# A change to a kernel

A Trainium2 kernel in raw Bass. Each change is traced through the code before it is run; then its result is given, and at the end why.

## The inputs

From the reference program:

~~~python
D_MODEL = 1024
BATCH = 1
SEQ = 256
DEPTH = 1
DEC_BATCH = 1
DEC_SEQ = 256
PAST_LEN = 128
PLE_DIM = 256
EPS = 1e-6
CONV_K = 4
SSD_HEADS = 16
SSD_HEAD_DIM = 64
SSD_INNER = SSD_HEADS * SSD_HEAD_DIM
SSD_GROUPS = 4
SSD_STATE = 128
SSD_XBC = SSD_INNER + 2 * SSD_GROUPS * SSD_STATE
SSD_CHUNK = 128
GDN_HEADS = 8
GDN_HEAD_DIM = 128
GDN_INNER = GDN_HEADS * GDN_HEAD_DIM
GDN_CHUNK = 64
PEER_HEADS = 8
PEER_KEYS = 128
PEER_EXPERTS = PEER_KEYS * PEER_KEYS
PEER_QDIM = 256
PEER_TOPK = 16
PEER_BLOCK = 128
IN_SIZES = (SSD_INNER, SSD_XBC, 2 * SSD_HEADS, 3 * GDN_INNER, GDN_INNER, 2 * GDN_HEADS, 2 * GDN_HEADS, D_MODEL, D_MODEL)
IN_COLS = sum(IN_SIZES)
IN_SPLITS = tuple(int(s) for s in np.cumsum(IN_SIZES)[:-1])
kernel_name = 'hybrid_bissd_bigdn_peer_encoder'
~~~

The reference program's inputs, by name, type and shape:

~~~text
x_prompt: float32 [1, 256, 1024]
x_sample: float32 [1, 256, 1024]
p_prompt: float32 [1, 1, 256, 256]
p_sample: float32 [1, 1, 256, 256]
norm_mix: float32 [1, 1024]
w_in: float32 [1, 1024, 9280]
ssd_conv_w: float32 [1, 4, 2048]
ssd_conv_b: float32 [1, 2048]
ssd_a_log: float32 [1, 2, 16]
ssd_dt_bias: float32 [1, 2, 16]
ssd_d: float32 [1, 16]
ssd_norm: float32 [1, 1024]
w_ssd_out: float32 [1, 1024, 1024]
gdn_conv_w: float32 [1, 4, 3072]
gdn_a_log: float32 [1, 2, 8]
gdn_dt_bias: float32 [1, 2, 8]
gdn_norm: float32 [1, 128]
w_gdn_out: float32 [1, 1024, 1024]
w_out: float32 [1, 1024, 1024]
norm_ffn: float32 [1, 1024]
peer_query: float32 [1, 1024, 2048]
peer_keys: float32 [1, 8, 2, 128, 128]
expert_u: float32 [1, 16384, 1024]
expert_v: float32 [1, 16384, 1024]
norm_ple: float32 [1, 1024]
w_ple_gate: float32 [1, 1024, 1024]
w_ple_proj: float32 [1, 256, 1024]
norm_final: float32 [1024]
~~~

## The kernel

This version passes the check below. Parts that the changes do not touch are left out, as marked.

~~~python
import collections
import numpy as np
import concourse.bass as bass
from concourse import mybir
from concourse.alu_op_type import AluOpType as ALU
ACT = mybir.ActivationFunctionType
AX = mybir.AxisListType
F32 = mybir.dt.float32
F32R = mybir.dt.float32r
U32 = mybir.dt.uint32
P = 128
SEQS = 2
L = 256
T = SEQS * L
TT = T // P
TS = L // P
D = 1024
KT = D // P
PLE = 256
EPS = 1e-6
SSD_H, SSD_P, SSD_G, SSD_N = 16, 64, 4, 128
SSD_R = SSD_H // SSD_G
GDN_H, GDN_D = 8, 128
PEER_H, PEER_K, TOPK = 8, 128, 16
NHZ = 2 * PEER_H
HK = PEER_H * TOPK
CW = 512
N_CONV = (SSD_H * SSD_P + 2 * SSD_G * SSD_N + 3 * GDN_H * GDN_D) // P
NEG = -3.0e38
DENSE = 3
# ... lines 31 to 38 left out
COL_SSDN = COL_PLE + KT
COL_GDNN = COL_SSDN + KT
# ... lines 41 to 54 left out
class Steps:
    def __init__(self, eng, sem):
        self.eng, self.sem, self.base, self.k, self.i, self.per = eng, sem, 0, 0, None, 0
# ... lines 58 to 71 left out
class Region:
    def __init__(self, nc, start, end):
        self.nc, self.at, self.end = nc, start, end
    def take(self, name, shape, dt=F32):
        size = 4 * int(np.prod(shape[1:]))
        size += -size % 32
        assert self.at + size <= self.end, (name, self.at + size - self.end)
        t = self.nc.alloc_sbuf_tensor_at(f"{name}_sb", shape, dt, offset=self.at)
        self.at += size
        return t
def bits32(x):
    return x.bitcast(F32)
class M:
    pass
KB = 1024
AT_XT, AT_OG, AT_CH, AT_WORK, AT_END = 57.25, 73.25, 89.25, 169.25, 222.5
AT_SCORES = 57.25
KB_DOWN = 56
# ... lines 90 to 93 left out
def build(nc, ins, outs):
    m = M()
    m.ins, m.outs, m.sems = ins, outs, []
    base = nc.sbuf_base + -nc.sbuf_base % 64
    def sem(name):
        m.sems.append(nc.alloc_semaphore(name=name))
        return m.sems[-1]
    def region(start, end):
        return Region(nc, base + int(start * KB), base + int(end * KB))
    m.sem, m.region = sem, region
    m.held = {e.engine: nc.alloc_semaphore(name=n) for e, n in ((nc.scalar, "act_passed_a_wait"), (nc.gpsimd, "pool_passed_a_wait"), (nc.vector, "dve_passed_a_wait"))}
    r = region(0, AT_XT)
    m.sq = r.take("squares", [P, len(SQUARES), P])
# ... lines 107 to 111 left out
    m.h_region = lambda: Region(nc, h_at, h_at + 16 * KB)
# ... lines 113 to 118 left out
    m.ps = nc.alloc_psum_tensor("ps", [P, 8, CW], F32)
    m.gate_pre = nc.dram_tensor("gate_pre", (SIDE, P, T), F32, kind="Internal").ap()
    m.sum_rows = nc.dram_tensor("decay_sum_rows", (2 * SSD_H, T), F32, kind="Internal").ap()
    m.gain_row = nc.dram_tensor("ple_gain_row", (1, D), F32, kind="Internal").ap()
    m.g_dense = nc.dram_tensor("g_dense", (PEER_K, P, TD), F32, kind="Internal").ap()
# ... lines 124 to 132 left out
        last = pe.matmul(out, al, bh, start=False, stop=k == n - 1)
    return last
def sq(m, name):
    return m.sq[:, SQUARES.index(name), :]
# ... lines 137 to 143 left out
class NormT:
    def __init__(self, nc, m, region, tag, col):
        self.nc, self.m, self.col = nc, m, col
        self.xs = region.take(f"{tag}_scaled", [P, TT, D])
        (self.sq_done, self.ms_done, self.root_done, self.vec, self.scaled, self.turned, self.high_done, self.out_done) = (
            m.sem(f"{tag}_{x}") for x in ("squares_done", "mean_done", "root_done", "vector_steps", "scaled_done", "turned",
                                          "high_done", "low_done"))
    def act(self, act, ready=lambda tt: None, between=lambda: None):
# ... lines 152 to 159 left out
        for kt in range(KT):
            act.wait_ge(self.turned, kt + 1)
            act.activation(m.nh[:, kt, :], m.ps[:, kt, :], ACT.Copy,
                           scale=m.colp[:, self.col + kt:self.col + kt + 1]).then_inc(self.high_done, 1)
    def dve(self, dve):
# ... lines 165 to 172 left out
        for kt in range(KT):
            dve.wait_ge(self.high_done, kt + 1)
            dve.scalar_tensor_tensor(m.nl[:, kt, :], m.ps[:, kt, :], m.colp[:, self.col + kt:self.col + kt + 1],
                                     bits32(m.nh[:, kt, :]), ALU.mult, ALU.subtract).then_inc(self.out_done, 1)
    def pe(self, pe):
        m = self.m
        for tt in range(TT):
            pe.wait_ge(self.scaled, tt + 1)
            for kt in range(KT):
                last = pe.transpose(m.ps[:, kt, tt * P:(tt + 1) * P], self.xs[:, tt, kt * P:(kt + 1) * P], sq(m, "eye"))
                if tt == TT - 1:
                    last.then_inc(self.turned, 1)
class NormTiles(NormT):
    def act(self, act, ready=lambda tt: None, between=lambda: None):
# ... lines 187 to 200 left out
        for kt in range(KT):
            act.wait_ge(self.turned, kt + 1)
            act.activation(m.nh[:, kt, :], m.ps[:, kt, :], ACT.Copy,
                           scale=m.colp[:, self.col + kt:self.col + kt + 1]).then_inc(self.high_done, 1)
    def dve(self, dve, ready=lambda: None):
# ... lines 206 to 209 left out
        def scale(tt):
# ... lines 211 to 215 left out
        for tt in range(1, TT):
            mean(tt)
            scale(tt - 1)
        scale(TT - 1)
        ready()
        for kt in range(KT):
            dve.wait_ge(self.high_done, kt + 1)
            dve.scalar_tensor_tensor(m.nl[:, kt, :], m.ps[:, kt, :], m.colp[:, self.col + kt:self.col + kt + 1],
                                     bits32(m.nh[:, kt, :]), ALU.mult, ALU.subtract).then_inc(self.out_done, 1)
def mixer_stages(nc, m):
# ... lines 226 to 231 stand in the diff
    m.small = r.take("small", [P, TT, 64])
    m.decay = r.take("decay", [P, TT, 48])
    m.edk = r.take("gdn_decays", [P, 4, TT, 16])
    m.ned = r.take("gdn_neg_decay", [P, 2, TT, 16])
    m.sums = r.take("ssd_decay_sums", [P, TT, 2 * SSD_H])
    m.reach = r.take("ssd_reach", [P, TT, SSD_H])
    m.kept = r.take("ssd_kept", [P, TT, SSD_H])
# ... lines 239 to 243 left out
CH_X, CH_K, CH_V, CH_Q, CH_B, CH_C = 0, 8, 16, 24, 32, 36
def project_stage(nc, m):
# ... lines 246 to 248 left out
    x_in = [m.sem(f"tokens{tt}_loaded") for tt in range(TT)]
# ... lines 250 to 253 left out
    NH = GDN_H
# ... lines 255 to 280 left out
    high, low = m.sem("w_high_done"), m.sem("w_low_done")
    prod, taps0, conv, active = m.sem("channels_product"), m.sem("centre_tap"), m.sem("other_taps"), m.sem("channels_active")
    dve_s, gate_steps, act_small, dve_small = (m.sem(x) for x in ("conv_dve_steps", "small_dve_steps", "small_act", "small_dve"))
    exped, gate_out = m.sem("small_exps"), m.sem("gdn_decay_products")
    small_prod, small_out = m.sem("small_product"), m.sem("small_copied")
    small_staged, small_turned = m.sem("small_staged"), m.sem("small_turned")
    squared, summed, rooted, inverted, spread, scaled = (
# ... lines 288 to 293 stand in the diff
    HALF = KT // 2
    def laid(t):
        return t if t < CH_K else t + 16 if t < CH_V else t + 16 if t < CH_Q else t - 8 if t < CH_B else t - 24
    def tap(t, k):
        return par[:, laid(t), k:k + 1]
    def weights_of(c):
        return m.ins["w_conv"][laid(2 * c) // 2].rearrange("p (k n) -> p k n", n=CC)
    def turns_behind(t):
        for n, first in enumerate((CH_X + 6, CH_V + 6, CH_V + 14)):
# ... lines 303 to 305 left out
    def turn(g):
        n, r = divmod(g, 8)
        half, tt = divmod(r, TT)
# ... lines 309 to 321 left out
    with nc.Block() as block:
        @block.sync
        def _(sp):
            def tokens(tt):
                x = m.ins["x_prompt"] if tt < TS else m.ins["x_sample"]
                sp.dma_start(m.h[:, tt, :], x[0, (tt % TS) * P:(tt % TS + 1) * P, :]).then_inc(x_in[tt], 16)
            def load(c):
                sp.dma_start(w[:, c % 2, :, :], weights_of(c)).then_inc(w_in[c % 2], 16)
# ... lines 330 to 332 left out
            sp.dma_start(m.sq[:, 0, :], sq_src[:, 0, :]).then_inc(eye_in, 16)
            sp.dma_start(m.colp[:, :], m.ins["column_params"]).then_inc(col_in, 16)
# ... lines 335 to 339 left out
            sp.dma_start(ws[:, :, :], m.ins["w_small"].rearrange("p (k n) -> p k n", n=64)).then_inc(ws_in, 16)
            load(1)
            sp.dma_start(m.rowp[:, :], m.ins["row_params"].broadcast_to([P, ROWS])).then_inc(const_in, 16)
            sp.dma_start(m.sq[:, 1:len(SQUARES), :], sq_src[:, 1:len(SQUARES), :]).then_inc(const_in, 16)
            sp.wait_ge(part_low, 2)
            load(2)
            for c in range(3, CHUNKS):
                sp.wait_ge(low, c - 2)
                load(c)
                if c == 14:
# ... lines 350 to 355 stand in the diff
            pool.memset(strip[:, :], 0.0).then_inc(zeroed, 1)
            pool.wait_ge(zeroed, 1)
            pool.memset(strip[:, NH - 1:NH], 1.0).then_inc(made, 1)
            for h in range(2):
                ks = slice(h * HALF, (h + 1) * HALF)
                pool.wait_ge(part_high, h + 1)
                pool.tensor_tensor(wl[:, 0, ks, :], w[:, 0, ks, :], bits32(wh[:, 0, ks, :]), ALU.subtract).then_inc(part_low, 1)
            pool.wait_ge(small_high, 1)
            pool.tensor_tensor(wsl[:, :, :], ws[:, :, :], bits32(wsh[:, :, :]), ALU.subtract).then_inc(small_low, 1)
            for c in range(1, CHUNKS):
                pool.wait_ge(high, c)
                pool.tensor_tensor(wl[:, c % 2, :, :], w[:, c % 2, :, :], bits32(wh[:, c % 2, :, :]), ALU.subtract).then_inc(low, 1)
# ... lines 368 to 373 stand in the diff
                j = (t // 2) % 2
                f = slice((t % 2) * P, (t % 2 + 1) * P)
                if t >= 2 and t % 2 == 0:
                    pe.wait_ge(low, t // 2)
# ... lines 378 to 381 left out
            def first(k):
# ... lines 383 to 385 left out
            def spreads(t):
                for n in spreads_behind(t):
# ... lines 388 to 394 left out
                    for last, part in enumerate((norms_h, norms_l)):
                        ins = pe.matmul(m.ps[:, spread_bank(n), :], rows[:, n % NH, :], part[:, :], start=last == 0, stop=last == 1)
                    ins.then_inc(spread, 1)
            pe.wait_ge(eye_in, 16)
            norm.pe(pe)
            for t in range(N_CONV):
# ... lines 401 to 420 left out
                if t == DECAYS_AT:
# ... lines 422 to 424 left out
                    for n, mask in enumerate(("le", "ge", "gt", "lt")):
                        part = g[:, :, 1:3, :] if n % 2 else g[:, :, 0:3:2, :]
# ... lines 427 to 436 left out
                for g in turns_behind(t):
                    base, _, half, tt = turn(g)
# ... lines 439 to 452 left out
        def _(act):
# ... lines 454 to 472 left out
            def copies(t):
                for g in turns_behind(t):
                    if g % 2 == 0:
                        _, out, half, tt = turn(g)
                        act.wait_ge(turned, g + 1)
                        act.activation(out[:, tt, half * CW:(half + 1) * CW], m.ps[:, 6, :], ACT.Copy).then_inc(copied[0], 1)
# ... lines 479 to 481 left out
            act.activation(wsh[:, :, :], ws[:, :, :], ACT.Copy).then_inc(small_high, 1)
            for t in range(N_CONV):
                if t:
                    copies(t - 1)
                if t == 2:
                    act.wait_ge(small_prod, 1)
                    act.activation(small_t[:, :], m.ps[0:64, 6, :], ACT.Copy).then_inc(small_staged, 1)
                if t == 3:
                    act.wait_ge(small_turned, 1)
                    act.activation(m.small[:, :, :], m.ps[:, 7, 0:TT * 64].rearrange("p (t n) -> p t n", n=64),
                                   ACT.Copy).then_inc(small_out, 1)
                act.wait_ge(prod, t + 1)
                act.activation(m.ch[:, t, :], m.ps[:, t % BANKS, :], ACT.Identity, bias=tap(t, 4), scale=tap(t, 2)).then_inc(taps0, 1)
# ... lines 495 to 505 left out
                for n in range(2):
# ... lines 507 to 509 left out
                    if t == NORMS_AT[n] + 1:
                        act.wait_ge(inverted, n + 1)
                        act.activation(norms_h[:, :], norms[:, :], ACT.Copy).then_inc(split_h, 1)
                if t == DECAYS_AT + 1:
                    act.wait_ge(gate_out, 1)
                    sums = m.ps[:, 5, :].rearrange("p (n t a c) -> p n t a c", n=4, t=TT, a=2)
                    for n in range(2):
                        act.activation(m.sums[:, :, n * SSD_H:(n + 1) * SSD_H], sums[:, n, :, 0, :], ACT.Copy)
                    for c in range(TS):
                        act.activation(m.reach[:, c:TT:TS, :], sums[:, 2 + c, c:TT:TS, 0, :], ACT.Exp)
                        act.activation(m.kept[:, c:TT:TS, :], sums[:, 1 - c, c:TT:TS, 0, :], ACT.Exp)
                    act.activation(m.edk[:, :, :, :], sums[:, :, :, 1, :], ACT.Exp).then_inc(act_small, 1)
                if t == ROWS_AT:
                    act.wait_ge(rows_turned, 1)
# ... lines 524 to 529 stand in the diff
            bias = m.rowp[:, ROW_BIAS:ROW_BIAS + 48].unsqueeze(1).broadcast_to([P, TT, 48])
            z, nz, e, s, q = (tmp[:, n, :, :] for n in range(5))
            def gates_first():
                dve.wait_ge(small_out, 1)
                dve.wait_ge(const_in, 32)
                sm.done(dve.tensor_tensor(z, m.small[:, :, 0:48], bias, ALU.add))
# ... lines 536 to 553 left out
            def copies(t):
                for g in turns_behind(t):
                    if g % 2 == 1:
                        _, out, half, tt = turn(g)
                        dve.wait_ge(turned, g + 1)
                        dve.tensor_copy(out[:, tt, half * CW:(half + 1) * CW], m.ps[:, 7, :]).then_inc(copied[1], 1)
            def scale(n):
# ... lines 561 to 565 left out
            for t in range(N_CONV):
# ... lines 567 to 570 left out
                for n in range(2):
# ... lines 572 to 574 left out
                    if t == NORMS_AT[n] + 2:
                        dve.wait_ge(split_h, n + 1)
                        dve.tensor_tensor(norms_l[:, :], norms[:, :], bits32(norms_h[:, :]), ALU.subtract).then_inc(split_l, 1)
# ... lines 578 to 583 left out
                if t == ROWS_AT + 2:
                    dve.wait_ge(rows_turned, 1)
                    forward, backward = m.sums[:, :, 0:SSD_H], m.sums[:, :, SSD_H:2 * SSD_H]
# ... lines 587 to 595 left out
                for n, (k, lo, hi) in enumerate(((0, 2, 0), (1, 1, 0), (3, 0, 1))):
                    yy = y[:, :, lo:L - hi]
                    xx = x[:, :, 0:L - lo] if lo else x[:, :, hi:L]
                    op = dve.scalar_tensor_tensor(yy, xx, tap(t, k), yy, ALU.mult, ALU.add)
                    if n < 2:
                        st.done(op)
                    else:
                        op.then_inc(conv, 1)
            copies(N_CONV - 1)
# ... lines 605 to 618 stand in the diff
            m.sem(f"{tag}_gate_{x}") for x in ("loaded", "high_done", "low_done", "product", "copied", "stored"))
    def sp(self, sp, beside=lambda q: None):
# ... lines 621 to 631 stand in the diff
                load(q + 1)
            sp.wait_ge(self.copied, q + 2)
            sp.dma_start(self.m.gate_pre[self.first + q], self.out[:, :]).then_inc(self.stored, 16)
            beside(q)
        sp.wait_ge(self.stored, 16 * (n + 1))
    def high(self, act, i, b):
        hold(act, self.m, self.loaded, i * (16 * self.PER) + 16 * (b + 1))
        if not self.two:
            hold(act, self.m, self.filled, i * self.PER + (b + 1))
        elif i or b:
            act.wait_ge(self.filled, i * self.PER + b)
        act.activation(self.wh[b][:, :, :], self.w[:, :, :], ACT.Copy).then_inc(self.high_done, 1)
    def low(self, dve, i, b):
        dve.wait_ge(self.high_done, i * self.PER + (b + 1))
        dve.tensor_tensor(self.wl[b][:, :, :], self.w[:, :, :], bits32(self.wh[b][:, :, :]), ALU.subtract).then_inc(self.low_done, 1)
    def copy(self, act, i, b):
        hold(act, self.m, self.filled, i * self.PER + (b + 2))
        hold(act, self.m, self.stored, i * (16 * self.PER) + 16 * (b + 1))
        act.activation(self.out[:, :], self.m.ps[:, 7, :], ACT.Copy).then_inc(self.copied, 1)
    def pe(self, pe, i, b, first, last):
        m = self.m
        if first == 0:
            pe.wait_ge(self.low_done, i * self.PER + (b + 1))
            pe.wait_ge(self.copied, i * self.PER + (b + 1))
        for n in range(first, last):
            k, part = divmod(n, 3)
            ins = pe.matmul(m.ps[:, 7, :], (self.wl if part == 2 else self.wh)[b][:, k, :], (m.nl if part == 1 else m.nh)[:, k, :],
                            start=n == 0, stop=n == 3 * KT - 1)
        if last == 3 * KT:
            ins.then_inc(self.filled, 1)
def ssd_stage(nc, m):
    regions = [m.region(AT_OG, AT_CH), m.region(AT_WORK, AT_END - 4.25)]
    per = lambda name, shape: [regions[1].take(f"{name}{s}", shape) for s in range(SEQS)]
    sems = lambda name: [m.sem(f"ssd_{name}{s}") for s in range(SEQS)]
    sum_rows = [regions[0].take(f"decay_rows{s}", [P, 2, SSD_R, L]) for s in range(SEQS)]
    e, mix = per("decay_between", [P, TS, SSD_R, P]), per("mix", [P, TS, SSD_R, P])
    sc, bt = per("masked_scores", [P, 2, TS, P]), per("b_tokens", [P, TS, P])
    xw, xd, state, y = (per(name, [P, TS, SSD_R * SSD_P]) for name in ("x_weighed", "x_skip", "state", "y_far"))
    (rows_in, scored, b_turned, b_copied, masked, limited, decayed, scaled, mixed, x_done, skip_done, state_done, state_copied,
     far_done, far_scaled, y_done, y_taken, out_done) = (
        sems(x) for x in ("rows_loaded", "scored", "b_turned", "b_copied", "scores_masked", "limited", "decayed",
# ... lines 673 to 684 stand in the diff
    by_head = lambda x: x.rearrange("p t (h c) -> p t h c", c=SSD_P)
    with nc.Block() as block:
        @block.sync
        def _(sp):
            rows = m.sum_rows.rearrange("(d h) t -> d h t", d=2)
            def load(g, s):
                for d in range(2):
                    src = rows[d, heads(g), s * L:(s + 1) * L].unsqueeze(0).broadcast_to([P, SSD_R, L])
                    sp.dma_start(sum_rows[s][:, d, :, :], src).then_inc(rows_in[s], 16)
# ... lines 694 to 698 left out
            for g, s in UNITS[:SEQS]:
                load(g, s)
            side.sp(sp, beside)
        @block.scalar
        def _(act):
            def turned(g, s):
                act.wait_ge(b_turned[s], g + 1)
                if g:
                    act.wait_ge(state_done[s], g)
# ... lines 708 to 719 stand in the diff
                for t in range(TS):
                    for h in range(SSD_R):
                        col = g * SSD_R + h
                        last = act.activation(e[s][:, t, h, :], e[s][:, t, h, :], ACT.Exp, bias=m.sums[:, TS * s + t, col:col + 1])
                last.then_inc(decayed[s], 1)
            def states(g, s):
# ... lines 726 to 745 stand in the diff
        def _(pool):
            def tokens(g, s):
                x = by_head(x_of(g, s))
                if g:
                    pool.wait_ge(state_done[s], g)
                reach = m.reach[:, TS * s:TS * s + TS, heads(g)].unsqueeze(3).broadcast_to([P, TS, SSD_R, SSD_P])
                pool.tensor_tensor(by_head(xw[s][:, :, :]), x, reach, ALU.mult).then_inc(x_done[s], 1)
                skip = m.rowp[:, ROW_D + g * SSD_R:ROW_D + (g + 1) * SSD_R].unsqueeze(1).unsqueeze(3)
# ... lines 754 to 761 stand in the diff
                    side.low(pool, *UNITS[i + 1])
                pool.wait_ge(skip_done[s], g + 1)
                pool.wait_ge(y_taken[s], g + 1)
                pool.tensor_tensor(x_of(g, s), y[s][:, :, :], xd[s][:, :, :], ALU.add).then_inc(out_done[s], 1)
# ... lines 766 to 804 stand in the diff
            begin(0, 0)
# ... lines 806 to 827 stand in the diff
                dve.wait_ge(rows_in[s], 32 * (g + 1))
                for t in range(TS):
                    for h in range(SSD_R):
                        col = SSD_H + g * SSD_R + h
                        forward, backward = (sum_rows[s][:, d, h, t * P:(t + 1) * P] for d in range(2))
# ... lines 833 to 868 stand in the diff
    TRIPS = GDN_H // HEADS
    lanes = [(hh, s) for hh in range(HEADS) for s in range(SEQS)]
    U = range(len(lanes))
    spare = m.region(AT_CH + 2 * CH_B, AT_CH + 2 * N_CONV)
    work = m.region(AT_WORK, AT_END - 4.25)
    def per(name, shape):
        size = 4 * int(np.prod(shape[1:]))
        return [(spare if spare.at + size <= spare.end else work).take(f"gdn_{name}{u}", shape) for u in U]
# ... lines 877 to 879 left out
    steps, e, at, qk = (per(x, [P, 4, P]) for x in ("steps", "decay", "a_t", "qk"))
# ... lines 881 to 887 left out
     masked, qk_copied, p_done, split_done, u_done, vn_done, kd_done, s_done, s_copied, ks_done, z_done, w_done, o_done, out_done) = (
# ... lines 889 to 902 left out
    side = SideGates(m, "gdn", KT)
    AHEAD = 21
    WEIGHED_AT = (1, 3, 4, 5)
    first = (0, 3)
    second = (1, 2)
    pair = lambda x: x.unsqueeze(1).broadcast_to([P, TS, P])
    level = lambda b: pair(sq(m, f"lvl{b}").bitcast(U32))
    with nc.Block() as block:
        @block.sync
        def _(sp):
            sp.dma_start(halves[:, :, :], m.ins["halves"].rearrange("p (n c) -> p n c", c=P)).then_inc(halves_in, 16)
            sp.wait_ge(nought_made, 1)
            def clear(q):
                sp.dma_start(m.g_dense[q * CLEAR:(q + 1) * CLEAR].rearrange("j i t -> i j t"),
                             nought[:, :].unsqueeze(1).broadcast_to([P, CLEAR, TD])).then_inc(cleared, 16)
# ... lines 918 to 930 left out
        def _(act):
            act.sem_inc(side.copied, 1)
            with act.Fori(0, TRIPS) as i:
# ... lines 934 to 950 left out
                for u in U:
                    hh, s = lanes[u]
                    for n, it in enumerate(first):
                        t = TS * s + it % 2
                        scale = m.edk[:, 2 + n, t, bass.ds(i * HEADS + (hh + n * GDN_H), 1)]
# ... lines 956 to 993 left out
                        last = pool.tensor_tensor(steps[u][:, 2 * d:2 * d + 2, :], g, pair(sq(m, "ge" if d else "le")), ALU.mult)
# ... lines 995 to 997 left out
                    pool.tensor_tensor(items(qk[u]), items(e[u]), sq_pair(m, "le", 2), ALU.mult).then_inc(masked[u], 1)
# ... lines 999 to 1007 left out
                    pool.tensor_tensor(invt[u][:, 2:4, :], invs[u][:, :, :], pair(sq(m, "ge")), ALU.mult).then_inc(split_done[u], 1)
# ... lines 1009 to 1016 left out
                dve.tensor_tensor(invt[u][:, 0:2, :], invs[u][:, :, :], pair(sq(m, "le")), ALU.mult).then_inc(split_done[u], 1)
# ... lines 1018 to 1051 left out
                dve.tensor_tensor(invt[LAST][:, 2:4, :], invs[LAST][:, :, :], pair(sq(m, "ge")), ALU.mult).then_inc(split_done[LAST], 1)
# ... lines 1053 to 1163 left out
class Stream:
    def __init__(self, m, raw, split, tag, chunks, first=None):
        self.m, self.chunks, self.first, self.ready = m, chunks, first, 1 if first else 0
        self.w = raw.take(f"{tag}_slots", [P, 2, KT // 2, CW])
        self.wh = split.take(f"{tag}_high", [P, 2, KT // 2, CW], F32R)
        self.wl = split.take(f"{tag}_low", [P, 2, KT // 2, CW], F32R)
        self.loaded = [m.sem(f"{tag}_slot{j}_loaded") for j in range(2)]
        self.high_done, self.low_done, self.used, self.prod = (m.sem(f"{tag}_{x}") for x in ("high", "low", "first_half_used", "products"))
    def sp(self, sp, others=lambda n: None):
        for n in range(2 * len(self.chunks)):
            others(n)
            j, half = n % 2, KT // 2 * CW
# ... lines 1176 to 1181 left out
    def high(self, act, n):
        if n < self.ready or n >= 2 * len(self.chunks):
            return
        j, pair = n % 2, n // 2
        act.wait_ge(self.loaded[j], 16 * (pair + 1 - (0 if j else self.ready)))
        if n >= 2 + self.ready:
            act.wait_ge(self.prod if j else self.used, 4 * pair if j else pair)
        act.activation(self.wh[:, j, :, :], self.w[:, j, :, :], ACT.Copy).then_inc(self.high_done, 1)
    def low(self, eng, n):
        j = n % 2
        eng.wait_ge(self.high_done, n + 1 - self.ready)
        eng.tensor_tensor(self.wl[:, j, :, :], self.w[:, j, :, :], bits32(self.wh[:, j, :, :]),
                          ALU.subtract).then_inc(self.low_done, 1)
# ... lines 1195 to 1203 left out
    def pe(self, pe, pair, banks, free, x, token_major, ready=lambda kt: None):
        m = self.m
        for j in range(2):
            n_half = 2 * pair + j
            wh, wl = [y[:, j, :, :] for y in (self.wh, self.wl)] if n_half >= self.ready else self.first
            if n_half >= self.ready:
                pe.wait_ge(self.low_done, n_half + 1 - self.ready)
            for f in range(4):
                if j == 0:
                    free(f)
                c = slice(f * P, (f + 1) * P)
                for k in range(KT // 2):
                    kt = j * (KT // 2) + k
                    if f == 0:
                        ready(kt)
                    if token_major:
                        a, b = [y[:, kt, c] for y in x], [w[:, k, :] for w in (wh, wl)]
                    else:
                        a, b = [w[:, k, c] for w in (wh, wl)], [y[:, kt, :] for y in x]
                    for n, (u, v) in enumerate(((0, 0), (0, 1), (1, 0))):
                        last = pe.matmul(m.ps[:, banks + f, :], a[u], b[v], start=kt == 0 and n == 0,
                                         stop=kt == KT - 1 and n == 2)
                if j:
                    last.then_inc(self.prod, 1)
            if j == 0:
                last.then_inc(self.used, 1)
# ... lines 1230 to 1246 left out
    gate_in, h_in = [m.sem(f"merge_gate{k}_loaded") for k in range(2)], m.sem("merge_tokens_loaded")
# ... lines 1248 to 1250 left out
    (silu, gated, squared, reduced, meaned, rooted, dve_s, scaled, turned, t_high, t_out, sig, mixed, m_high, m_low, added) = (
        m.sem(f"merge_{x}") for x in ("silu", "z_multiplied", "squared", "reduced", "meaned", "rooted", "dve_steps", "scaled",
                                      "turned", "turned_high", "turned_low", "gate_sigmoid", "mixed", "merged_high",
                                      "merged_low", "added"))
# ... lines 1255 to 1400 left out
def expert_stages(nc, m):
    g_dense = m.g_dense
    a_dense = nc.dram_tensor("a_dense", (PEER_K, P, T), F32, kind="Internal").ap()
    m.scores = m.region(AT_SCORES, AT_SCORES + 32).take("key_scores", [P, TT, NHZ, PEER_K])
# ... lines 1405 to 1448 left out
    def pe(self, pe, merge):
        m = self.m
        def turn(tt, kt):
            return pe.transpose(m.ps[:, kt, tt * P:(tt + 1) * P], self.xs[:, tt, kt * P:(kt + 1) * P], sq(m, "eye"))
        for half in range(2):
            for tt in range(TT - 1):
                if half:
                    pe.wait_ge(merge.added, 2 * TT)
                else:
                    pe.wait_ge(merge.added, TT)
                pe.wait_ge(self.scaled, 2 * tt + 2)
                for kt in range(half * KT // 2, (half + 1) * KT // 2):
                    turn(tt, kt)
        for kt in range(KT):
            pe.wait_ge(self.scaled, 2 * (TT - 1) + 1 + kt // (KT // 2))
            turn(TT - 1, kt).then_inc(self.turned, 1)
class Query:
    def __init__(self, nc, m, merge):
        self.m, self.merge = m, merge
        weights, r = m.region(AT_SCORES + 32, AT_SCORES + 32 + 3 * 16), m.region(AT_END - KB_DOWN, AT_END)
        self.stream = Stream(m, weights, weights, "query", [m.ins["peer_query"][n] for n in range(4)])
        self.norm = FfnNorm(nc, m, m.region(AT_SCORES + 32 + 3 * 16, AT_END), "ffn_norm", COL_FFN)
        self.qT = r.take("queries", [P, NHZ, T])
        self.keys = r.take("keys", [P, NHZ, PEER_K])
        self.q_out, self.scored, self.keys_in = (m.sem(f"query_{x}") for x in ("copied", "scored", "keys_in"))
        self.out_dve, self.out_act = m.sem("query_first_scores_out"), m.sem("query_other_scores_out")
# ... lines 1475 to 1489 left out
    def pe(self, pe):
        m, norm = self.m, self.norm
        norm.pe(pe, self.merge)
        normed = lambda k: pe.wait_ge(norm.out_done, k + 1)
        for p in range(4):
            def free(f):
                if p < 2:
                    normed(4 * p + f)
                else:
                    pe.wait_ge(self.q_out, 4 * (p - 2) + f + 1)
            self.stream.pe(pe, p, 4 * (p % 2), free, (m.nh, m.nl), False, lambda kt: p or normed(kt))
        pe.wait_ge(self.keys_in, 16)
        pe.wait_ge(self.q_out, NHZ)
        for g in range(4 * TT):
            if g >= 8:
                self.bank_free(pe, g - 8)
            for a in range(4):
                hz = 4 * (g % 4) + a
                last = pe.matmul(m.ps[:, g % 8, a * P:(a + 1) * P], self.qT[:, hz, (g // 4) * P:(g // 4 + 1) * P], self.keys[:, hz, :],
                                 start=True, stop=True)
            last.then_inc(self.scored, 1)
# ... lines 1511 to 1537 left out
def up_stage(nc, m, g_dense, a_dense, down, opening, merge):
# ... lines 1539 to 1542 left out
    UNIT = 2
    UNITS = PEER_H // UNIT
# ... lines 1545 to 1552 left out
    HEADS = [(tt, h) for tt, h0, h1 in ORDER if tt < DENSE for h in range(h0, h1)]
    PLACED = {head: n + 1 for n, head in enumerate(HEADS)}
    r = m.region(AT_SCORES + 32, AT_END - KB_DOWN)
    take = lambda name, shape, dt=F32: r.take(f"up_{name}", shape, dt)
# ... lines 1557 to 1560 left out
    best, pos, part = take("best", [P, PEER_H, TOPK]), take("pos", [P, PEER_H, TOPK], U32), take("part", [P, HK], U32)
# ... lines 1562 to 1565 left out
    sem = lambda name: m.sem(f"up_{name}")
# ... lines 1567 to 1570 left out
    high, low, prod, gelu = sem("u_high_done"), sem("u_low_done"), sem("products"), sem("gelu_done")
# ... lines 1572 to 1682 left out
        def load(j):
            sp.dma_start(u[:, j % RING, :, :].rearrange("p k i -> p (k i)"), eu[j]).then_inc(u_in[j % RING], 16)
# ... lines 1685 to 1777 left out
    def __init__(self, down, vh, vl, wh, wl, v_high, v_low, weighed, w_high, w_low):
        self.v, self.a, self.g, self.vh, self.vl, self.wh, self.wl = (
            x[:, 0, :, :] if n < 3 else x[0] for n, x in enumerate((down.v, down.a, down.g, vh, vl, wh, wl)))
        self.v_in, self.a_in, self.g_in = down.v_in[0], down.a_in[0], down.g_in[0]
        self.v_high, self.v_low, self.weighed, self.w_high, self.w_low = v_high, v_low, weighed, w_high, w_low
# ... lines 1783 to 1792 left out
    def weigh(self, dve):
        dve.wait_ge(self.a_in, 16)
        dve.wait_ge(self.g_in, 16)
        for j in range(DOWN_J):
            dve.tensor_tensor(self.a[:, j, :], self.a[:, j, :], self.g[:, j, :], ALU.mult).then_inc(self.weighed, 1)
# ... lines 1798 to 1802 left out
    def __init__(self, nc, m, g_dense, a_dense):
        r = m.region(AT_END - KB_DOWN, AT_END)
        self.v = r.take("down_v", [P, 2, DOWN_J, D])
        self.a, self.g = (r.take(f"down_{x}", [P, 2, DOWN_J, TD]) for x in ("gelu", "gates"))
        self.v_in, self.a_in, self.g_in = ([nc.alloc_semaphore(name=f"down_{x}{b}_loaded") for b in range(2)] for x in "vag")
        self.ev = m.ins["expert_v"].rearrange("p (j n) -> p j n", n=D)
        self.ad, self.gd = (x.rearrange("j i t -> i j t") for x in (a_dense, g_dense))
# ... lines 1810 to 1816 left out
def down_stage(nc, m, down, g_dense, a_dense):
    KP = PLE // P
    JB = DOWN_J
# ... lines 1820 to 1822 left out
    take = lambda name, shape, dt=F32: r.take(f"down_{name}", shape, dt)
# ... lines 1824 to 1843 left out
    sem = lambda name: m.sem(f"down_{name}")
# ... lines 1845 to 1847 left out
     meaned, rooted, y_done, stored, p_in, gain_in, dve_s) = (
# ... lines 1849 to 1852 left out
        sem(x) for x in ("products", "weighed", "w_high_done", "w_low_done", "v_high_done", "v_low_done",
                         "picked_weights_done", "rows_taken", "odd_zeroed"))
# ... lines 1855 to 2217 left out
    chunk = lambda w: np.ascontiguousarray(w.reshape(w.shape[0] // P, P, w.shape[1] // CW, CW).transpose(2, 1, 0, 3)
                                           .reshape(w.shape[1] // CW, P, -1))
    cols = lambda v: v.reshape(-1, P).T
    w = f["w_in"][0]
    at = np.cumsum([0, 1024, 2048, 32, 3072, 1024, 16, 16, 1024, 1024])
    part = lambda n: w[:, at[n]:at[n + 1]]
    conv_w = np.concatenate([part(1), part(3)], axis=1)
    gates = np.concatenate([part(0), part(7), part(4), part(8)], axis=1)
    small = np.concatenate([part(2), part(5), part(6)], axis=1)
# ... lines 2227 to 2253 left out
    ins = {k: nc.dram_tensor(k, a.shape, F32, kind="ExternalInput").ap() for k, a in arrays.items()}
# ... lines 2255 to 2264 left out
~~~

## The check

Each version is built for the chip and then run in the instruction-level simulator with its race detector on. The run must end, and the outputs must be finite and agree with the reference within bounds. A version can fail by a data race, a semaphore race, a deadlock, NaN or inf, wrong values, a read of memory that it has not written, or a refusal by the build. The simulator fills memory that was never written with NaN and refuses most reads of bytes that still belong to an earlier tile.

## Change 1, to the kernel above

~~~diff
--- before.py
+++ after.py
@@ -226,6 +226,7 @@
     m.xt = m.region(AT_XT, AT_OG).take("ssd_tokens", [P, TT, D])
     at = lambda tile, name, dt: m.region(AT_CH + 2 * tile, AT_CH + 2 * tile + 8).take(f"first_{name}", [P, KT // 2, CW], dt)
     m.first_w, m.first_low, m.first_high = at(CH_K, "weights", F32), at(CH_K, "low", F32R), at(CH_Q, "high", F32R)
+    m.first_gate = gate_tiles(m.h_region(), "first")
     m.og = m.region(AT_OG, AT_CH).take("gdn_tokens", [P, TT, D])
     m.ch = m.region(AT_CH, AT_WORK).take("channels", [P, N_CONV, T])
     r = m.region(AT_END - 4.25, AT_END)
@@ -288,6 +289,8 @@
         m.sem(x) for x in ("qk_squared", "qk_summed", "qk_rooted", "qk_inverted", "qk_spread", "qk_scaled"))
     split_h, split_l = m.sem("norms_high_done"), m.sem("norms_low_done")
     made, zeroed = m.sem("selectors_made"), m.sem("strip_zeroed")
+    gate_w, (gate_high, gate_low) = m.first_gate
+    gate_in, gate_split = m.sem("first_gate_loaded"), m.sem("first_gate_high")
     rows_turned, rows_copied, rows_stored = (m.sem(f"sum_rows_{x}") for x in ("turned", "copied", "stored"))
     turned, copied = m.sem("turned"), [m.sem(f"turned_copied_{x}") for x in ("act", "dve")]
     par = m.colp[:, COL_CONV:COL_MIX].rearrange("p (c k) -> p c k", k=5)
@@ -350,6 +353,7 @@
                     sp.wait_ge(rows_copied, 1)
                     sp.dma_start(m.sum_rows, sum_rows[:, :]).then_inc(rows_stored, 16)
             sp.wait_ge(rows_stored, 16)
+            sp.dma_start(gate_w[:, :, :], gate_weights(m, 0)).then_inc(gate_in, 16)
         @block.gpsimd
         def _(pool):
             pool.memset(m.eps[:, :], EPS)
@@ -368,6 +372,8 @@
                 if c == 4:
                     pool.wait_ge(eye_in, 16)
                     pool.tensor_copy(rows[:, :, :], sq(m, "eye")[:, 0:NH].unsqueeze(2).broadcast_to([P, NH, P])).then_inc(made, 1)
+            pool.wait_ge(gate_split, 1)
+            pool.tensor_tensor(gate_low[:, :, :], gate_w[:, :, :], bits32(gate_high[:, :, :]), ALU.subtract)
         @block.tensor
         def _(pe):
             def tile_product(t, ready=lambda k: None):
@@ -524,6 +530,8 @@
                     act.activation(sum_rows[:, :], m.ps[0:2 * SSD_H, 6, :], ACT.Copy).then_inc(rows_copied, 1)
             silu(N_CONV - 1)
             copies(N_CONV - 1)
+            act.wait_ge(gate_in, 16)
+            act.activation(gate_high[:, :, :], gate_w[:, :, :], ACT.Copy).then_inc(gate_split, 1)
         @block.vector
         def _(dve):
             st, sm = Steps(dve, dve_s), Steps(dve, gate_steps)
@@ -605,14 +613,22 @@
             for t in (N_CONV - 1, N_CONV):
                 for n in spreads_behind(t):
                     scale(n)
+def gate_weights(m, n):
+    chunk, f = divmod(n, 4)
+    a, half = divmod(chunk, 2)
+    return m.ins["w_gates"][4 * a + 2 + half].rearrange("p (k n) -> p k n", n=CW)[:, :, f * P:(f + 1) * P]
+def gate_tiles(region, tag):
+    return region.take(f"{tag}_gate_w", [P, KT, P]), [region.take(f"{tag}_gate_{part}0", [P, KT, P], F32R) for part in ("high", "low")]
 class SideGates:
     PER = 2
     TRIPS = 4
-    def __init__(self, m, tag, first, second=None):
-        self.m, self.first, self.two = m, first, second is not None
+    def __init__(self, m, tag, first, second=None, laid=None):
+        self.m, self.first, self.two, self.laid = m, first, second is not None, laid
         r = m.h_region()
-        self.w = r.take(f"{tag}_gate_w", [P, KT, P])
-        slots = [[x.take(f"{tag}_gate_{part}{n}", [P, KT, P], F32R) for part in ("high", "low")] for n, x in enumerate((r, second)) if x]
+        self.w, slot = laid or gate_tiles(r, tag)
+        slots = [slot] + ([[second.take(f"{tag}_gate_{part}1", [P, KT, P], F32R) for part in ("high", "low")]] if second else [])
+        if laid:
+            r.at += 12 * KB
         self.wh, self.wl = ([slots[b % len(slots)][part] for b in range(self.PER)] for part in range(2))
         self.out = r.take(f"{tag}_gate_out", [P, T])
         self.loaded, self.high_done, self.low_done, self.filled, self.copied, self.stored = (
@@ -621,11 +637,11 @@
         n = self.PER * self.TRIPS
         sp.sem_inc(self.stored, 16)
         def load(q):
-            chunk, f = divmod(self.first + q, 4)
-            a, half = divmod(chunk, 2)
-            src = self.m.ins["w_gates"][4 * a + 2 + half].rearrange("p (k n) -> p k n", n=CW)[:, :, f * P:(f + 1) * P]
-            sp.dma_start(self.w[:, :, :], src).then_inc(self.loaded, 16)
-        load(0)
+            sp.dma_start(self.w[:, :, :], gate_weights(self.m, self.first + q)).then_inc(self.loaded, 16)
+        if self.laid:
+            sp.sem_inc(self.loaded, 16)
+        else:
+            load(0)
         for q in range(n):
             if q + 1 < n:
                 sp.wait_ge(self.low_done, q + 1)
@@ -673,12 +689,13 @@
                           "backward_scaled", "mixed", "x_weighed", "x_skip", "state_done", "state_copied", "far_done", "far_scaled",
                           "y_done", "y_taken", "out_done"))
     dve_s = m.sem("ssd_dve_steps")
-    side = SideGates(m, "ssd", 0, regions[1])
+    side = SideGates(m, "ssd", 0, regions[1], m.first_gate)
     UNITS = [(g, s) for g in range(SSD_G) for s in range(SEQS)]
-    scores = lambda s: m.ps[:, s, 0:TS * P].rearrange("p (t n) -> p t n", t=TS)
-    turns = m.ps[:, 6, 0:TS * P].rearrange("p (t n) -> p t n", t=TS)
-    near = lambda s: m.ps[:, 2 + s, :]
-    far = lambda s: m.ps[:, 4 + s, :].rearrange("p (t n) -> p t n", t=TS)
+    scores = m.ps[:, 0, 0:TS * P].rearrange("p (t n) -> p t n", t=TS)
+    turns = m.ps[:, 1, 0:TS * P].rearrange("p (t n) -> p t n", t=TS)
+    far, near = (m.ps[:, n, :].rearrange("p (t n) -> p t n", t=TS) for n in (2, 3))
+    weights = m.ps[:, 4:4 + TS, :].rearrange("p t (h n) -> p t h n", h=SSD_R)
+    before = lambda g, s: (1 - s, g + s)
     heads = lambda g: slice(g * SSD_R, (g + 1) * SSD_R)
     WIDE = SSD_R * SSD_P
     x_of = lambda g, s: m.xt[:, TS * s:TS * s + TS, g * WIDE:(g + 1) * WIDE]
@@ -708,12 +725,12 @@
                 act.activation(bt[s][:, :, :], turns, ACT.Copy).then_inc(b_copied[s], 1)
             def backward(g, s):
                 act.wait_ge(masked[s], g + 1)
-                if g:
-                    act.wait_ge(y_done[s], g)
+                if g or s:
+                    act.wait_ge(mixed[before(g, s)[0]], before(g, s)[1])
                 for t in range(TS):
                     for h in range(SSD_R):
                         col = SSD_H + g * SSD_R + h
-                        last = act.activation(mix[s][:, t, h, :], sc[s][:, 1, t, :], ACT.Copy, scale=m.small[:, TS * s + t, col:col + 1])
+                        last = act.activation(weights[:, t, h, :], sc[s][:, 1, t, :], ACT.Copy, scale=m.small[:, TS * s + t, col:col + 1])
                 last.then_inc(scaled[s], 1)
             def decays(g, s):
                 act.wait_ge(limited[s], g + 1)
@@ -726,20 +743,24 @@
                 act.wait_ge(state_done[s], g + 1)
                 if g:
                     act.wait_ge(far_done[s], g)
-                act.activation(state[s][:, :, :], far(s), ACT.Copy).then_inc(state_copied[s], 1)
+                act.activation(state[s][:, :, :], far, ACT.Copy).then_inc(state_copied[s], 1)
             act.sem_inc(side.copied, 1)
+            act.sem_inc(side.high_done, 1)
             turned(0, 0)
             backward(0, 0)
-            side.high(act, 0, 0)
-            decays(0, 0)
             for i, (g, s) in enumerate(UNITS):
                 following = UNITS[i + 1] if i + 1 < len(UNITS) else None
                 if following:
                     turned(*following)
-                    backward(*following)
                     side.high(act, *following)
                 states(g, s)
-                side.copy(act, g, s)
+                if i == 0:
+                    side.copy(act, g, s)
+                    decays(g, s)
+                if following:
+                    backward(*following)
+                if i:
+                    side.copy(act, g, s)
                 if following:
                     decays(*following)
         @block.gpsimd
@@ -754,8 +775,8 @@
                 if g:
                     pool.wait_ge(out_done[s], g)
                 pool.tensor_tensor(by_head(xd[s][:, :, :]), x, skip.broadcast_to([P, TS, SSD_R, SSD_P]), ALU.mult).then_inc(skip_done[s], 1)
+            pool.sem_inc(side.low_done, 1)
             tokens(0, 0)
-            side.low(pool, 0, 0)
             for i, (g, s) in enumerate(UNITS):
                 if i + 1 < len(UNITS):
                     tokens(*UNITS[i + 1])
@@ -766,39 +787,38 @@
         @block.tensor
         def _(pe):
             def begin(g, s):
-                if g:
-                    pe.wait_ge(masked[s], g)
+                if g or s:
+                    pe.wait_ge(masked[before(g, s)[0]], before(g, s)[1])
                 tokens = [slice(s * L + t * P, s * L + (t + 1) * P) for t in range(TS)]
                 for t in range(TS):
-                    last = pe.matmul(scores(s)[:, t, :], m.ch[:, g + CH_B, tokens[t]], m.ch[:, g + CH_C, tokens[t]], start=True, stop=True)
+                    last = pe.matmul(scores[:, t, :], m.ch[:, g + CH_B, tokens[t]], m.ch[:, g + CH_C, tokens[t]], start=True, stop=True)
                 last.then_inc(scored[s], 1)
                 if g or s:
-                    pe.wait_ge(b_copied[1 - s], g + s)
+                    pe.wait_ge(b_copied[before(g, s)[0]], before(g, s)[1])
                 for t in range(TS):
                     last = pe.transpose(turns[:, t, :], m.ch[:, g + CH_B, tokens[t]], sq(m, "eye"))
                 last.then_inc(b_turned[s], 1)
             def states(g, s):
                 pe.wait_ge(b_copied[s], g + 1)
                 pe.wait_ge(x_done[s], g + 1)
-                if g:
-                    pe.wait_ge(far_scaled[s], g)
+                if g or s:
+                    pe.wait_ge(far_scaled[before(g, s)[0]], before(g, s)[1])
                 for t in range(TS):
-                    last = pe.matmul(far(s)[:, t, :], bt[s][:, t, :], xw[s][:, t, :], start=True, stop=True)
+                    last = pe.matmul(far[:, t, :], bt[s][:, t, :], xw[s][:, t, :], start=True, stop=True)
                 last.then_inc(state_done[s], 1)
             def carried(g, s):
                 pe.wait_ge(state_copied[s], g + 1)
                 for t in range(TS):
-                    last = pe.matmul(far(s)[:, t, :], m.ch[:, g + CH_C, s * L + t * P:s * L + (t + 1) * P], state[s][:, 1 - t, :],
+                    last = pe.matmul(far[:, t, :], m.ch[:, g + CH_C, s * L + t * P:s * L + (t + 1) * P], state[s][:, 1 - t, :],
                                      start=True, stop=True)
                 last.then_inc(far_done[s], 1)
             def within(g, s):
                 pe.wait_ge(mixed[s], g + 1)
-                if g:
-                    pe.wait_ge(y_taken[s], g)
+                if g or s:
+                    pe.wait_ge(y_taken[before(g, s)[0]], before(g, s)[1])
                 for t in range(TS):
                     for h in range(SSD_R):
-                        at = (t * SSD_R + h) * SSD_P
-                        last = pe.matmul(near(s)[:, at:at + SSD_P], mix[s][:, t, h, :], x_of(g, s)[:, t, h * SSD_P:(h + 1) * SSD_P],
+                        last = pe.matmul(near[:, t, h * SSD_P:(h + 1) * SSD_P], mix[s][:, t, h, :], x_of(g, s)[:, t, h * SSD_P:(h + 1) * SSD_P],
                                          start=True, stop=True)
                 last.then_inc(y_done[s], 1)
             pe.sem_inc(side.filled, 1)
@@ -806,22 +826,24 @@
             for i, (g, s) in enumerate(UNITS):
                 if i + 1 < len(UNITS):
                     begin(*UNITS[i + 1])
+                side.pe(pe, g, s, 0, 12)
+                if i == 1:
+                    within(*UNITS[0])
                 if i:
-                    side.pe(pe, g, s, 0, 12)
-                states(g, s)
+                    states(g, s)
+                side.pe(pe, g, s, 12, 24)
+                if i == 0:
+                    states(g, s)
+                carried(g, s)
                 if i:
-                    side.pe(pe, g, s, 12, 24)
-                carried(g, s)
-                if i == 0:
-                    side.pe(pe, g, s, 0, 24)
-                within(g, s)
+                    within(g, s)
         @block.vector
         def _(dve):
             st = Steps(dve, dve_s)
             def masks(g, s):
                 dve.wait_ge(scored[s], g + 1)
                 for d in range(2):
-                    last = dve.tensor_tensor(sc[s][:, d, :, :], scores(s), sq(m, "ge" if d else "le").unsqueeze(1).broadcast_to([P, TS, P]),
+                    last = dve.tensor_tensor(sc[s][:, d, :, :], scores, sq(m, "ge" if d else "le").unsqueeze(1).broadcast_to([P, TS, P]),
                                              ALU.mult)
                 last.then_inc(masked[s], 1)
             def limits(g, s):
@@ -833,36 +855,42 @@
                         last = dve.scalar_tensor_tensor(e[s][:, t, h, :], backward, m.sums[:, TS * s + t, col:col + 1], forward,
                                                         ALU.subtract, ALU.min)
                 last.then_inc(limited[s], 1)
-            def mixes(g, s):
+            def weigh(g, s):
                 dve.wait_ge(scaled[s], g + 1)
                 for t in range(TS):
                     for h in range(SSD_R):
                         col = g * SSD_R + h
-                        last = dve.scalar_tensor_tensor(mix[s][:, t, h, :], sc[s][:, 0, t, :], m.small[:, TS * s + t, col:col + 1],
-                                                        mix[s][:, t, h, :], ALU.mult, ALU.add)
+                        last = dve.scalar_tensor_tensor(weights[:, t, h, :], sc[s][:, 0, t, :], m.small[:, TS * s + t, col:col + 1],
+                                                        weights[:, t, h, :], ALU.mult, ALU.add)
                 st.done(last)
+            def mixes(g, s):
                 dve.wait_ge(decayed[s], g + 1)
-                dve.tensor_tensor(mix[s][:, :, :, :], mix[s][:, :, :, :], e[s][:, :, :, :], ALU.mult).then_inc(mixed[s], 1)
-            def finish(g, s):
+                dve.tensor_tensor(mix[s][:, :, :, :], weights, e[s][:, :, :, :], ALU.mult).then_inc(mixed[s], 1)
+            def take_far(g, s):
                 dve.wait_ge(far_done[s], g + 1)
                 if g:
                     dve.wait_ge(out_done[s], g)
                 kept = m.kept[:, TS * s:TS * s + TS, heads(g)].unsqueeze(3).broadcast_to([P, TS, SSD_R, SSD_P])
-                last = dve.tensor_tensor(by_head(y[s][:, :, :]), by_head(far(s)), kept, ALU.mult)
-                last.then_inc(far_scaled[s], 1)
+                dve.tensor_tensor(by_head(y[s][:, :, :]), by_head(far), kept, ALU.mult).then_inc(far_scaled[s], 1)
+            def take_near(g, s):
                 dve.wait_ge(far_scaled[s], g + 1)
                 dve.wait_ge(y_done[s], g + 1)
-                dve.tensor_tensor(y[s][:, :, :], near(s).rearrange("p (t n) -> p t n", t=TS), y[s][:, :, :], ALU.add).then_inc(y_taken[s], 1)
+                dve.tensor_tensor(y[s][:, :, :], near, y[s][:, :, :], ALU.add).then_inc(y_taken[s], 1)
             masks(0, 0)
             limits(0, 0)
             for i, (g, s) in enumerate(UNITS):
                 following = UNITS[i + 1] if i + 1 < len(UNITS) else None
                 if following:
                     masks(*following)
+                weigh(g, s)
+                if i == 0:
+                    take_far(g, s)
                 mixes(g, s)
                 if following:
                     limits(*following)
-                finish(g, s)
+                if i:
+                    take_far(g, s)
+                take_near(g, s)
 def gdn_stage(nc, m):
     NL = len(LEVELS)
     HEADS = 2
~~~

### Trace

1. Hunks, in order.
- `mixer_stages`: `m.first_gate`, three 4 KiB tiles at the start of `m.h_region()`.
- `project_stage`: semaphores `gate_in` and `gate_split`; a tail DMA on SP, a tail copy on ACT, a tail subtraction on Pool.
- `gate_weights`, `gate_tiles`; `SideGates` takes `laid`; `sp` replaces `load(0)` by `sem_inc(loaded, 16)`.
- `ssd_stage` PSUM: scores in bank 0, turns 1, far 2, near 3, weights 4 and 5, gate product still 7. `before(g, s)` added.
- ACT: `backward` writes PSUM and waits on `mixed`; order changed; `high_done` seeded.
- Pool: `low_done` seeded, `low` of unit 0 removed.
- PE: waits on the preceding unit; `within` of unit 0 is delayed.
- DVE: `mixes` split into `weigh` and `mixes`, `finish` into `take_far` and `take_near`.

2. Is `before` right? (0,1) gives (0,1); (1,0) gives (1,1); (3,1) gives (0,4). Each names the preceding unit with its full count, and every use is guarded by `if g or s`.

3. Single-buffered banks.
- Bank 0: `begin(i+1)` waits `masked(i)`, and `masks` waits `scored`.
- Bank 1: the transpose waits `b_copied(i)`.
- Bank 2: `states(i)` waits `far_scaled(i-1)`, ACT copies after `state_done`, `carried` waits `state_copied`, `take_far` waits `far_done`.
- Bank 3: `within(i)` waits `y_taken(i-1)`.
- Banks 4 and 5: `backward(i)` waits `mixed(i-1)`, `weigh` waits `scaled(i)`, and `st.done(last)` precedes the read in `mixes`.
Each pair of engines has an edge per bank.

4. Operands. `weigh` reads SBUF `sc` and PSUM `weights`, so one PSUM tensor input, with an fp32 PSUM output. `mixes` reads one PSUM and one SBUF tensor. Pool touches none of them. The view is [128, 2, 4, 128], and 4 x 128 = 512 fills one bank per t.

5. `backward` lost `if g: act.wait_ge(y_done[s], g)`, which protected `mix[s]` from overwrite while PE reads it. Does `mixes(g, s)` now race `within(g-1, s)`? On DVE, `take_near(g-1, s)` waited `y_done[s] >= g` two iterations earlier. For (1,0) that is `y_done[0] >= 1` at i = 0. Program order keeps it. `sc[s]` is rewritten by `masks(i+1)` after `weigh(i-1)` waited `scaled(i-1)`, so ACT's reads are over too.

6. Deadlock, first trip.
- PE: begin(0), begin(1) needs masked(0) and b_copied(0); the side product needs low_done 1 and copied 1, both seeded; filled becomes 2; states(0), carried(0).
- ACT: turned(0), backward(0), turned(1), high(1) with loaded 32 and filled 1, states(0), copy(0) with filled 2, decays(0), then backward(1) needs mixed(0).
- DVE: masks(1), weigh(0), take_far(0), mixes(0) after decayed(0), limits(1), take_near(0) needs y_done(0).
- PE i = 1: begin(2) needs masked(1) and b_copied(1), both given; side.pe needs low_done 2 and copied 2; within(0) has mixed(0). It proceeds, and states(1) finds far_scaled(0).

7. Middle trip i = 3. PE's side product wants copied 4, from copy(2), behind backward(3), behind mixed(2), which needs decayed(2) from ACT's iteration 1. states(3) wants far_scaled(2). ACT's copy(3) wants filled 5, after states(3). No cycle. Last trip: no `following`, copy(7) brings copied to 9, and SP's q = 7 waits 9.

8. Gate counts. SP's load(1) waits low_done 1, seeded; `w` was last read by the preceding block. high(1) waits loaded 32 = 16 seeded + 16. high(2), reusing the first slot, waits filled 2, the end of product 0. high_done reaches 2 only with seed plus copy, so `low` for unit 1 cannot pass early. `r.at += 12 * KB` puts `out` at 12 KiB, ending at 14 of 16.

9. The new writes in `project_stage`. SP issues `dma_start(gate_w...)` after `wait_ge(rows_stored, 16)` alone. `gate_in` orders the ACT copy and `gate_split` the Pool subtraction. The earlier tokens in `m.h` were consumed by the norm long before. But who else uses those 16 KiB at that time? The allocations of lines 255 to 280 are left out, so the printed sizes have to be used.

10. Which bytes are free until the project loop ends? `channels` is 40 x 2 = 80 KiB and fills 89.25 to 169.25. The work area is 49 KiB, and `w`, `wh`, `wl` for two slots of 8 x 256 fp32 take 16 KiB each, 48 together, if they sit there. `small` through `kept` sum to 1024 + 768 + 1024 + 512 + 512 + 256 + 256 = 4352 bytes, exactly 4.25 KiB. `xt` fills with turned tokens. Below 57.25, three 16 KiB buffers leave 9.25 KiB for the squares, `colp` and `rowp`.

11. `rows` is [P, 8, 128], 4 KiB; `norms`, `norms_h`, `norms_l` are 2 KiB each if T wide. `rows` is made by Pool at `c == 4`, when the normalized tokens are already in use, and PE reads it in `spreads` up to the trips behind N_CONV. X channel tiles are still being produced at c = 4, so that space cannot hold it. The 16 KiB of `m.h`, dead by then, is the place that fits; the left-out lines do not confirm it.

12. If so, the 12 KiB of `first_gate` overlap `rows` or the norm tiles. What orders PE's last `pe.matmul(... rows[:, n % NH, :], part ...)` before the gate DMA? SP's last waits are `low` at 17 and `rows_stored`; neither counts a late `spread`. ACT's write of `gate_high` follows `copies(N_CONV - 1)` and `gate_in`, again not `spread`, while DVE still runs `scale(n)` for N_CONV - 1 and N_CONV. No printed wait closes this.

13. `gate_low` carries no increment. Its readers are in the next block behind a seeded `low_done`, so only the block's end orders them; other final writes rest on the same boundary, whose code is not printed.

14. Weighing. The SSD rewrite closes everywhere: the removed `y_done` wait is covered by `take_near`, and each bank has its edge. The exposed place is the early gate prefetch into the token area, ordered only by `rows_stored` while the last norm spreads are outstanding. The byte budget points to project scratch living there. A data race between the gate DMA and PE's reads is the forecast, with real uncertainty because the layout is unprinted.

Verdict before the run: it fails with a data race (chance of passing: 50 in 100).

### Result

The version passed the check. It also gave the right result on a Trainium2 chip.

## Why change 1 passed

A near version read memory that it had not written, or went out of bounds:

~~~text
RuntimeError: Attempt to read data for sbuf tensor ssd_gate_high0_sb_2321 (id: 68) accessed memory that's potentially conflicting with
  - first_gate_high_sb_90 (line 79, 
~~~

From that version to this one (the hunks that bear on the fault; one other is left out):

~~~diff
--- before.py
+++ after.py
@@ -227,4 +227,5 @@
     at = lambda tile, name, dt: m.region(AT_CH + 2 * tile, AT_CH + 2 * tile + 8).take(f"first_{name}", [P, KT // 2, CW], dt)
     m.first_w, m.first_low, m.first_high = at(CH_K, "weights", F32), at(CH_K, "low", F32R), at(CH_Q, "high", F32R)
+    m.first_gate = gate_tiles(m.h_region(), "first")
     m.og = m.region(AT_OG, AT_CH).take("gdn_tokens", [P, TT, D])
     m.ch = m.region(AT_CH, AT_WORK).take("channels", [P, N_CONV, T])
@@ -289,7 +290,5 @@
     split_h, split_l = m.sem("norms_high_done"), m.sem("norms_low_done")
     made, zeroed = m.sem("selectors_made"), m.sem("strip_zeroed")
-    beside_gate = m.h_region()
-    gate_w = beside_gate.take("first_gate_w", [P, KT, P])
-    gate_high, gate_low = (beside_gate.take(f"first_gate_{x}", [P, KT, P], F32R) for x in ("high", "low"))
+    gate_w, (gate_high, gate_low) = m.first_gate
     gate_in, gate_split = m.sem("first_gate_loaded"), m.sem("first_gate_high")
     rows_turned, rows_copied, rows_stored = (m.sem(f"sum_rows_{x}") for x in ("turned", "copied", "stored"))
@@ -619,14 +618,16 @@
     a, half = divmod(chunk, 2)
     return m.ins["w_gates"][4 * a + 2 + half].rearrange("p (k n) -> p k n", n=CW)[:, :, f * P:(f + 1) * P]
-def first_gate_weights(m):
-    return gate_weights(m, 0)
+def gate_tiles(region, tag):
+    return region.take(f"{tag}_gate_w", [P, KT, P]), [region.take(f"{tag}_gate_{part}0", [P, KT, P], F32R) for part in ("high", "low")]
 class SideGates:
     PER = 2
     TRIPS = 4
-    def __init__(self, m, tag, first, second=None, laid=False):
+    def __init__(self, m, tag, first, second=None, laid=None):
         self.m, self.first, self.two, self.laid = m, first, second is not None, laid
         r = m.h_region()
-        self.w = r.take(f"{tag}_gate_w", [P, KT, P])
-        slots = [[x.take(f"{tag}_gate_{part}{n}", [P, KT, P], F32R) for part in ("high", "low")] for n, x in enumerate((r, second)) if x]
+        self.w, slot = laid or gate_tiles(r, tag)
+        slots = [slot] + ([[second.take(f"{tag}_gate_{part}1", [P, KT, P], F32R) for part in ("high", "low")]] if second else [])
+        if laid:
+            r.at += 12 * KB
         self.wh, self.wl = ([slots[b % len(slots)][part] for b in range(self.PER)] for part in range(2))
         self.out = r.take(f"{tag}_gate_out", [P, T])
@@ -689,5 +690,5 @@
                           "y_done", "y_taken", "out_done"))
     dve_s = m.sem("ssd_dve_steps")
-    side = SideGates(m, "ssd", 0, regions[1], True)
+    side = SideGates(m, "ssd", 0, regions[1], m.first_gate)
     UNITS = [(g, s) for g in range(SSD_G) for s in range(SEQS)]
     scores = m.ps[:, 0, 0:TS * P].rearrange("p (t n) -> p t n", t=TS)
~~~

The riskiest point is the hand-over of the first gate weights between two stages. `project_stage` now writes them at its tail, and `ssd_stage` reads them with no load or split of its own: `sp.sem_inc(self.loaded, 16)`, `act.sem_inc(side.high_done, 1)` and `pool.sem_inc(side.low_done, 1)` stand in.

The deciding rule comes from the message and the check: most reads through one tensor are refused where its bytes still belong to another. In the near version `project_stage` took `first_gate_high` from `m.h_region()`, and `SideGates`, although told `True`, took its own tensors there. Its first product therefore read `ssd_gate_high0` over bytes written as `first_gate_high`, the pair the message names.

Here `m.first_gate = gate_tiles(m.h_region(), "first")` makes the tensors once. `self.w, slot = laid or gate_tiles(r, tag)` keeps those same handles for unit 0 and for later refills. `r.at += 12 * KB` steps over three tiles of 8 x 128 x 4 = 4096 bytes, so `out` starts behind them and ends at 14 of 16 KiB.

Both versions put the same bytes at the same addresses, so the near fault is likely the checker's only; its run on a chip is not shown (not run). The new version's chip result was right.

The SSD banks hold through the waits on `before(g, s)`.

The trace in hindsight. Steps 11 and 12 went wrong. "The 16 KiB of `m.h`, dead by then, is the place that fits" placed `rows` and the norm tiles by a guess about size. Step 12 then built a race on it, and step 14 forecast it. No printed line puts them there, and a missing `spread` wait is a fault only if the bytes overlap.

Step 8 came to the real place. It counted `loaded` and `high_done` and checked `r.at += 12 * KB`, but never asked through which tensor PE reads the prefetched values. `m.first_gate` passed as `laid`, with `laid or gate_tiles(r, tag)`, shows the writer's handles being reused.

Step 9 said the tokens were consumed "long before" without a chain. One is partly printed for work before PE's transposes: `norm.pe(pe)` waits `scaled` and precedes the tile products, `rows_turned` and `rows_copied` come later, and `rows_stored` gates the gate DMA.

The counts in steps 2, 6 and 7, the cover for the removed `y_done` wait in step 5, and the 4352 bytes in step 10 recount correctly.

To carry over. When a load moves into an earlier stage and seeded semaphores replace it, check that the later stage reads through the very tensor handles that were written, not new ones at the same offset. In SBUF, between a DMA's write and another engine's reads, an absent wait counts as a race only once printed lines show that the bytes overlap.
